# A change to a kernel

A Trainium2 kernel in Tile. Each change is traced through the code before it is run; then its result is given, and at the end why.

## The inputs

From the reference program:

~~~python
D_MODEL = 1024
BATCH = 1
SEQ = 1024
DEPTH = 1
CHUNK = 64
EPS = 1e-6
SSD_EXPAND = 2
SSD_INNER = SSD_EXPAND * D_MODEL
SSD_HEAD_DIM = 64
SSD_HEADS = SSD_INNER // SSD_HEAD_DIM
SSD_GROUPS = 4
SSD_HPG = SSD_HEADS // SSD_GROUPS
SSD_STATE = 128
SSD_CONV = 4
SSD_XBC = SSD_INNER + 2 * SSD_GROUPS * SSD_STATE
SCONV_DIM = D_MODEL
SCONV_K = 3
FFN_HIDDEN = ((8 * D_MODEL + 767) // 768) * 256
IN_SIZES = (SSD_INNER, SSD_XBC, SSD_HEADS, SCONV_DIM, SCONV_DIM, SCONV_DIM, D_MODEL, D_MODEL)
IN_DIM = sum(IN_SIZES)
IN_SPLITS = tuple(int(v) for v in np.cumsum(IN_SIZES)[:-1])
kernel_name = 'hybrid_ssd_shortconv_gated_block'
_drawn_inputs = setup_inputs
def setup_inputs(seed: int = 0) -> dict:
    key = jax.random.key(seed)
    ks = jax.random.split(key, 20)
    f32 = jnp.float32
    def nrm(k, shape, scale):
        return jax.random.normal(k, shape, f32) * scale
    x = jax.random.normal(ks[0], (BATCH, SEQ, D_MODEL), f32)
    dt_init = jnp.exp(jax.random.uniform(ks[5], (DEPTH, SSD_HEADS), f32, np.log(1e-3), np.log(1e-1)))
    dt_bias = dt_init + jnp.log(-jnp.expm1(-dt_init))
    return {
        'x': x,
        'norm_mix_w': 1.0 + nrm(ks[1], (DEPTH, D_MODEL), 0.05),
        'w_in': nrm(ks[2], (DEPTH, D_MODEL, IN_DIM), D_MODEL ** -0.5),
        'ssd_conv_w': nrm(ks[3], (DEPTH, SSD_CONV, SSD_XBC), SSD_CONV ** -0.5),
        'ssd_conv_b': nrm(ks[4], (DEPTH, SSD_XBC), 0.01),
        'dt_bias': dt_bias,
        'a_log': jnp.log(jax.random.uniform(ks[6], (DEPTH, SSD_HEADS), f32, 1.0, 16.0)),
        'd_skip': 1.0 + nrm(ks[7], (DEPTH, SSD_HEADS), 0.1),
        'ssd_norm_w': 1.0 + nrm(ks[8], (DEPTH, SSD_INNER), 0.05),
        'w_ssd_proj': nrm(ks[9], (DEPTH, SSD_INNER, D_MODEL), SSD_INNER ** -0.5),
        'sconv_w': nrm(ks[10], (DEPTH, SCONV_K, SCONV_DIM), SCONV_K ** -0.5),
        'w_sconv_proj': nrm(ks[11], (DEPTH, SCONV_DIM, D_MODEL), SCONV_DIM ** -0.5),
        'w_o': nrm(ks[12], (DEPTH, D_MODEL, D_MODEL), D_MODEL ** -0.5),
        'norm_ffn_w': 1.0 + nrm(ks[13], (DEPTH, D_MODEL), 0.05),
        'w_gate': nrm(ks[14], (DEPTH, D_MODEL, FFN_HIDDEN), D_MODEL ** -0.5),
        'w_up': nrm(ks[15], (DEPTH, D_MODEL, FFN_HIDDEN), D_MODEL ** -0.5),
        'w_down': nrm(ks[16], (DEPTH, FFN_HIDDEN, D_MODEL), FFN_HIDDEN ** -0.5),
        'final_norm_w': 1.0 + nrm(ks[17], (D_MODEL,), 0.05),
    }
def setup_inputs(seed=0):
    import zlib
    import numpy as np
    out = dict(_drawn_inputs(seed))
    spreads = {}
    factors = {'ssd_conv_b': 8.0}
    for name, (base, spread) in spreads.items():
        noise = np.random.default_rng([zlib.crc32(name.encode()), seed]).standard_normal(out[name].shape)
        drawn = base * np.exp(spread * noise) if base else spread * noise
        out[name] = __import__('jax').numpy.asarray(drawn.astype(out[name].dtype))
    for name, factor in factors.items():
        out[name] = (out[name] * factor).astype(out[name].dtype)
    return out
~~~

## The kernel

This version passes the check below. Parts that the changes do not touch are left out, as marked.

~~~python
from contextlib import ExitStack
import concourse.bass as bass
import concourse.tile as tile
from concourse import mybir
from concourse._compat import with_exitstack
from concourse.masks import make_identity, make_upper_triangular
F32 = mybir.dt.float32
F32R = mybir.dt.float32r
AF = mybir.ActivationFunctionType
ALU = mybir.AluOpType
P = 128
S = 1024
D = 1024
KT = D // P
NT = S // P
G = 4
HPG = 8
H = G * HPG
# ... lines 19 to 22 left out
C0 = B0 + G * NS
DT0 = C0 + G * NS
SB0 = DT0 + H
SC0 = SB0 + D
SX0 = SC0 + D
GA0 = SX0 + D
GB0 = GA0 + D
# ... lines 30 to 34 left out
def hybrid_block(ctx: ExitStack, tc: tile.TileContext, x, nmw, w_in, cw, cb, dtb, alog, dsk, snw,
                 wssd, scw, wsc, wo, nfw, wg, wu, wd, fnw, out):
# ... lines 37 to 41 left out
    cp = ctx.enter_context(tc.tile_pool(name="cp", bufs=1))
    pp = ctx.enter_context(tc.tile_pool(name="pp", bufs=NPAGES))
    sp = ctx.enter_context(tc.tile_pool(name="sp", bufs=2))
    sm = ctx.enter_context(tc.tile_pool(name="sm", bufs=8, space=bass.MemoryType.PSUM))
    dr = ctx.enter_context(tc.tile_pool(name="dr", bufs=1, space=bass.MemoryType.DRAM))
# ... lines 47 to 53 left out
        return sm.tile([P, 512], F32, tag="sm", name=nm(s))
    HB = (P, 2, 512)
    def split(src, s, shape, neg=False):
        hi = page(s + "h", shape, F32R)
        lo = page(s + "l", shape, F32R)
        if neg:
            nc.scalar.activation(hi, src, AF.Copy, scale=-1.0)
            nc.vector.scalar_tensor_tensor(lo, src, -1.0, hi.bitcast(F32), op0=ALU.mult, op1=ALU.subtract)
        else:
            nc.scalar.activation(hi, src, AF.Copy)
            nc.vector.tensor_sub(lo, src, hi.bitcast(F32))
# ... lines 65 to 90 left out
    def rows_sq_on(eng, acc, s):
        src, xn, ssq = acc
        i = len(xn)
        t, r = page(s + "n"), src[i]
# ... lines 95 to 99 left out
    def rows_acc(src, s):
        return src, [], sp.tile([P, len(src)], F32, tag="ssq", name=nm(s + "ss"))
    def rows_sq(src, s, engs="aaaa"):
        acc = rows_acc(src, s)
        for e in engs:
            rows_sq_on(e, acc, s)
        return acc
    def rows_scale(src, xn, ssq, act=(), pool=()):
        r = rstd_of(ssq, D, "n")
        for i in range(len(src)):
            if i in pool:
                nc.gpsimd.tensor_scalar(xn[i], src[i], r[:, i:i + 1], 1.0, op0=ALU.mult, op1=ALU.mult)
            elif i in act:
                nc.scalar.activation(xn[i], src[i], AF.Copy, scale=r[:, i:i + 1])
            else:
                nc.vector.tensor_scalar_mul(xn[i], src[i], r[:, i:i + 1])
        return xn
    def fill(rows, raw, half, wcol):
        for k in range(KT):
# ... lines 119 to 122 left out
            for i in range(4):
                nc.tensor.transpose(pt[:, i * P:(i + 1) * P], rows[i][:, k * P:(k + 1) * P], ident)
# ... lines 125 to 130 left out
    class Slab:
        def __init__(self, src, shape, s="w"):
            self.src, self.shape, self.s = src, shape, s
            self.st = self.hl = None
        def load(self):
            if self.st is None:
                self.st = page(self.s + "s", self.shape)
                nc.sync.dma_start(self.st, self.src)
        def split(self):
            if self.hl is None:
                self.load()
# ... lines 142 to 144 left out
    def wslab(w, c0, cols=P, r0=0):
        return Slab(w[r0:r0 + D, c0:c0 + cols].rearrange("(k p) f -> p k f", p=P), (P, KT, cols))
    def wrows(w, r0, n, c0, cols):
        return Slab(w[r0:r0 + n * P, c0:c0 + cols].rearrange("(k p) f -> p k f", p=P), (P, n, cols))
    side = []
    def pump(n=1):
        for _ in range(n):
            while side:
                try:
                    next(side[0])
# ... lines 155 to 161 left out
    def pump_aux():
        while aux:
            try:
                next(aux[0])
# ... lines 166 to 169 left out
    def run(jobs):
        slabs = [j[0] for j in jobs]
        for i, (slab, pe, ev) in enumerate(jobs):
            slab.split()
            for k in range(i + 1, min(i + 1 + LS, len(slabs))):
                slabs[k].split()
            for k in range(i + 1, min(i + 1 + LD, len(slabs))):
                slabs[k].load()
            wh, wl = slab.hl
            slab.hl = None
            ev(pe(wh, wl))
            del wh, wl
    def every(gen):
        for _ in gen:
            pass
    xt = [page("x") for _ in range(NT)]
    wdt_s = sp.tile([P, KT * H], F32, tag="eb", name="wdts").rearrange("p (k h) -> p k h", h=H)
    warm = cp.tile([P, 1], F32, name="warm")
    nc.scalar.activation(warm, epst, AF.Sqrt)
# ... lines 189 to 201 stand in the diff
    d2 = cp.tile([16, 2], F32, name="d2")
# ... lines 203 to 212 stand in the diff
    nmc = cols[:, 96:104]
    nfc = cols[:, 104:112]
    cbc = lambda i: cols[:, 112 + i:113 + i]
    snc = lambda i: cols[:, 136 + i:137 + i]
    scc = lambda k, i: cols[:, 152 + k * 8 + i:153 + k * 8 + i]
# ... lines 218 to 232 stand in the diff
    pac = cp.tile([P, NT, H], F32, name="pac")
    V = nc.vector
    def time_steps(ps):
        a = cp.tile([P, 1], F32, name="a")
        nc.scalar.activation(a, al, AF.Exp)
        V.tensor_scalar_mul(a, a, -1.0)
        t1, t2 = page("ts", (P, 4, 256)), page("ts", (P, 4, 256))
        u, e, r, q, ac = t1[:, 0], t1[:, 1], t1[:, 2], t1[:, 3], t2[:, 0]
        raw = page("tr", (H, S))
        for hf in range(2):
            nc.scalar.activation(raw[:, hf * 512:hf * 512 + 512], ps[hf][:H], AF.Identity, bias=dtbc)
        for i in range(4):
            nc.sync.dma_start(u[32 * i:32 * i + 32, :], raw[:, i * 256:i * 256 + 256])
        nc.gpsimd.memset(ac, 1.0)
# ... lines 247 to 252 stand in the diff
            V.tensor_scalar_add(r, e, 2.0)
            V.reciprocal(r, r)
            yield
            V.tensor_mul(e, e, r)
            V.tensor_mul(q, e, e)
            V.tensor_scalar_mul(r, q, 2.0 / 17)
            yield
            for n in (15, 13, 11, 9, 7, 5, 3):
                V.scalar_tensor_tensor(r, r, 2.0 / n, q, op0=ALU.add, op1=ALU.mult)
                if n in (11, 5):
                    yield
            V.scalar_tensor_tensor(r, r, 2.0, e, op0=ALU.add, op1=ALU.mult)
            V.scalar_tensor_tensor(u, u, 0.0, r, op0=ALU.max, op1=ALU.add)
            yield
            V.tensor_scalar_mul(e, u, a)
            V.tensor_tensor_scan(q, ac, e, 0.0, op0=ALU.mult, op1=ALU.add)
# ... lines 269 to 279 left out
            nc.scalar.activation(e, q, AF.Exp)
            keep(e_d, e)
            yield
            V.tensor_mul(r, r, u)
            yield
            for src, dst in ((u, dtt), (q, pac), (r, wdt)):
                pt = bank("tt")
                for c in range(2):
                    nc.tensor.transpose(pt[:, c * P:(c + 1) * P], src[:, c * P:(c + 1) * P], ident)
                for c in range(2):
                    nc.scalar.activation(dst.rearrange("p (q c) h -> p c q h", c=2)[:, c],
                                         pt[:, c * P:(c + 1) * P].rearrange("p (q h) -> p q h", h=H), AF.Copy)
            yield
        side.append(rest())
    halves, norms, kept = {}, [], {}
# ... lines 295 to 309 stand in the diff
    def prep(j):
        g, c = items[j]
        ab = bufs[j] = page("ab", (P, HPG, P))
        nc.sync.dma_start(ab.rearrange("p h l -> p (h l)"),
                          ac_d[c, g * HPG:g * HPG + HPG].rearrange("h l -> (h l)").partition_broadcast(P))
    def prep_eb(j):
        g, c = items[j]
        if c > 0:
            eb = bufs["e", j] = sp.tile([P, 4, P], F32, tag="eb", name=nm("eb"))
            for i in range(2):
                nc.sync.dma_start(eb[64 * i:64 * i + 64, :, :],
                                  e_d[c, g * HPG:g * HPG + HPG].rearrange("(r j) l -> j r l", j=2)[i].partition_broadcast(64))
    def prep2(j):
        g, c = items[j]
        ab = bufs[j]
# ... lines 325 to 386 left out
    def part2(j):
# ... lines 388 to 393 left out
        state = cur.get("state")
# ... lines 395 to 414 left out
        for r in range(4):
            for i in range(2):
                nc.tensor.matmul(pdg[64 * i:64 * i + 64, r * P:(r + 1) * P], xx[:, 0, 2 * r + i, :],
                                 ab[:, 2 * r + i, :], start=True, stop=True)
        if c > 0:
            V.tensor_add(t, t, pdg)
        for i in range(2):
            o = slice(i * 2 * P, i * 2 * P + 2 * P)
            src = (t if c > 0 else pdg)[:, o].rearrange("p (r l) -> p r l", l=P)
            V.tensor_add(y[i], y[i], src)
        if c % 4 == 3:
            norms.append(norm(g, c // 4, *cur.pop(j // 4)["y"]))
        if j + 2 < len(items):
            prep_eb(j + 2)
    def norm(g, hf, y0, y1):
# ... lines 430 to 437 stand in the diff
        yield
        for y, z in zip(ys, (zs, z)):
            nc.gpsimd.tensor_mul(y, y, z)
        yield
        yield
        sa, sb = page("sa", HB), page("sa", HB)
        nc.scalar.activation(sa, y0, AF.Square)
        nc.scalar.activation(sb, y1, AF.Square)
        yield
        V.tensor_add(sa, sa, sb)
        V.tensor_add(sa[:, 0], sa[:, 0], sa[:, 1])
        yield
        yield
        pq = bank("pq")
        for c in range(4):
            nc.tensor.matmul(pq[:, c:c + 1], sa[:, 0, c * P:(c + 1) * P], ones, start=True, stop=True)
        rs = rstd_of(pq[:, 0:4], INNER // G, "g")
        yield
        yield
        prt = bank("prt")
        nc.tensor.transpose(prt[:4, :P], rs, ident)
        rst = sp.tile([4, P], F32, tag="rst", name=nm("rst"))
        nc.scalar.activation(rst, prt[:4, :P], AF.Copy)
        rd_ = rs_d[2 * g + hf]
        nc.sync.dma_start(rd_, rst)
        rbc = page("rbc", (P, 512))
        nc.sync.dma_start(rbc, rd_.rearrange("c l -> (c l)").partition_broadcast(P))
        yield
        yield
        yield
# ... lines 468 to 477 stand in the diff
        b11, b21 = kept.pop(g)
        b12, b22 = ys
        t1, t2 = page("s1", HB), page("s2", HB)
        for t, a, b, f in ((t1, b11, b12, "T1"), (t2, t1, b22, "T2"), (b12, b12, b22, "T3"), (b21, b21, t2, "T4")):
            V.tensor_add(t, a, b)
            nc.sync.dma_start(yt_d[f][256 * g:256 * g + 256, :].rearrange("(k p) f -> p k f", p=P), t)
            yield
    def scans():
        def step_norms():
            for n in list(norms):
                if next(n, 0) == 0:
                    norms.remove(n)
        def one(f, j):
            f(j)
            step_norms()
# ... lines 493 to 503 left out
                one(part2, j - 1)
                yield
        one(part2, len(items) - 1)
        yield
        while norms:
            step_norms()
            yield
    def conv_silu(i):
        def f(u):
            acc = page("cv")
            nc.scalar.activation(acc, u, AF.Identity, bias=cbc(i), scale=cwc(3, i))
            yield
            for sh in (1, 2, 3):
                V.scalar_tensor_tensor(acc[:, sh:], u[:, :S - sh], cwc(3 - sh, i), acc[:, sh:],
                                       op0=ALU.mult, op1=ALU.add)
                if sh < 3:
# ... lines 520 to 532 stand in the diff
    def conv_sc(j):
        def f(u):
            held[j] = u
            return
            yield
        return f
    def conv_sx(j):
        def f(u):
            sc = held[j]
            V.tensor_mul(sc, u, sc)
            yield
            v = held[j] = page("v")
            nc.scalar.activation(v, sc, AF.Copy, scale=scc(2, j))
            yield
            for sh in (1, 2):
                V.scalar_tensor_tensor(v[:, sh:], sc[:, :S - sh], scc(2 - sh, j), v[:, sh:],
                                       op0=ALU.mult, op1=ALU.add)
                yield
        return f
    def conv_sb(j):
        def f(u):
            v = held.pop(j)
            V.tensor_mul(v, u, v)
            nc.sync.dma_start(v_d[j], v)
            yield
            if j in (5, 7):
                aux.append(v_sums(j - 5))
        return f
    def gate_raw(dst):
        hold = []
        def f(ps, hf):
            if hf == 0:
                hold.append(page("gt"))
            nc.scalar.activation(hold[0][:, hf * 512:hf * 512 + 512], ps, AF.Copy)
            if hf:
                nc.scalar.dma_start(dst, hold.pop())
# ... lines 569 to 571 left out
    B_OF = {1: "B11", 2: "B21", 3: "B22", 4: "T4", 5: "T1", 6: "T2", 7: "T3"}
# ... lines 573 to 577 left out
    def weight_sums(kind, d, pieces):
        for w1, r1, w2, r2, at, n in pieces:
            def blk_of(a, b):
                i, l = (a, b) if kind == "S" else (b, a)
                return ((w1, w2)[l - 1])[(r1, r2)[l - 1]:(r1, r2)[l - 1] + n, (i - 1) * 512:i * 512]
            f = [None] + [d[f"{kind}{i}"][at:at + n, :] for i in range(1, 5)]
            if kind == "S":
# ... lines 585 to 599 left out
    def weight_forms(s, kind, kh):
        return {f"{kind}{i}": dr.tile([kh * P, 576], F32, name=f"{s}_d{i}")[:, 0:512] for i in range(1, 5)}
    FU = FT // 2
    sc_d, ss_d = weight_forms("sc", "S", 4), weight_forms("ss", "S", 8)
    wo_d, w_d = weight_forms("wo", "T", 4), weight_forms("wd", "T", FU)
    vt_d, yt_d = weight_forms("vt", "T", 4), weight_forms("yt", "T", 8)
    def yk(l, k):
        return k // 2 * 4 + 2 * l + k % 2
    def v_sums(k):
        return weight_sums("T", vt_d, [(v_g[0], k * P, v_g[1], k * P, k * P, 256)])
    def all_weight_sums():
        yield from weight_sums("S", sc_d, [(wsc, a, wsc, 512 + a, a, 256) for a in (0, 256)])
        yield from weight_sums("S", ss_d, [(wssd, 512 * g, wssd, 512 * g + 256, 256 * g, 256) for g in range(G)])
        yield from weight_sums("T", wo_d, [(wo, a, wo, 512 + a, a, 256) for a in (0, 256)])
        yield from weight_sums("T", w_d, [(wd, a, wd, FU * P + a, a, n)
# ... lines 615 to 620 left out
    def wfrm(d, f, k, n):
        return lambda t: nc.sync.dma_start(t, d[f][k * P:(k + n) * P, :].rearrange("(k p) f -> p k f", p=P))
    class Chunk:
# ... lines 624 to 627 left out
        def load(self):
            self.raw = []
            for f, of, s in ((self.g.fa, A_OF, "ca"), (self.g.fb, B_OF, "cb")):
                src = f(of[self.n], self.k, self.w)
                if callable(src):
                    t = page(s, (P, self.w, 512))
                    src(t)
                    src = t
                self.raw.append(src)
# ... lines 637 to 644 left out
        def pe(self, m):
# ... lines 646 to 648 left out
            if self.k == 0 and n in (2, 5):
                if m == 0:
                    g.chain["d"] = []
                if m % 2 == 0:
                    g.chain["d"] += [bank("gd"), bank("gd")]
            o = self.bank(m)
            mo = slice(m * P, (m + 1) * P)
            (ah, al), (bh, bl) = self.ops
            for k in range(self.w):
                mmc(o, ah[:, k, mo], al[:, k, mo], bh[:, k, :], bl[:, k, :],
# ... lines 659 to 664 left out
    class Stream:
        def __init__(self, *gemms):
            self.chunks = [c for g in gemms for c in g.chunks]
            self.at = self.ld = self.sp = 0
        def ahead(self, loads, splits):
            while self.ld < min(loads, len(self.chunks)):
                self.chunks[self.ld].load()
                self.ld += 1
# ... lines 673 to 675 left out
        def step(self):
            c = self.chunks[self.at]
            self.at += 1
            self.ahead(self.at + 4, self.at + 2)
# ... lines 680 to 687 left out
    T = {}
    def put(name, pages):
        T[name] = []
        for pg in pages:
            T[name].append(split(pg, "t", HB))
            yield
    def half_b(name, k):
        h, l = T[name][k // 2]
        return h[:, k % 2, :], l[:, k % 2, :]
    class Pair:
# ... lines 698 to 701 left out
        def sums(self, what):
# ... lines 703 to 705 left out
            elif what == "S2":
                self.s2 = page("s2", (P, 4, P))
                V.tensor_sub(self.s2, x[:, 4:8], y[:, 0:4])
            elif what == "S1":
                V.tensor_add(x[:, 0:4], x[:, 0:4], x[:, 4:8])
            elif what == "S4":
# ... lines 712 to 715 left out
        def hi(self, what):
            if what in ("A1", "S4"):
                t = [page("wh", (P, KT, P), F32R), page("wl", (P, KT, P), F32R)]
# ... lines 719 to 731 left out
        def pe(self, n):
            ah, al = self.ops.pop(n)
# ... lines 734 to 738 left out
            for k in range(4):
                bh, bl = half_b(B_OF[n], k)
                mmc(o, ah[:, k], al[:, k], bh, bl, k == 0 and n in (1, 2, 5), k == 3 and n in (2, 3, 4))
        def ev(self, n):
# ... lines 743 to 746 left out
            elif n == 2:
                V.tensor_add(self.u1[:, lo], self.u1[:, lo], self.d)
            elif n == 6:
                nc.scalar.activation(self.u1[:, hi], self.b, AF.Copy)
            elif n == 5:
                self.u2 = page("u")
                nc.scalar.activation(self.u2[:, hi], self.d, AF.Copy)
            elif n == 7:
                V.tensor_add(self.u2[:, hi], self.u2[:, hi], self.b)
            elif n == 3:
# ... lines 757 to 764 left out
    x_pairs = [Pair(XBC0 + i * P, (conv_silu(i), conv_silu(i + 1))) for g in range(G)
# ... lines 766 to 781 left out
    slots = [(p, n) for n in (1, 2, 5, 6, 7, 3, 4) for p in first] + \
# ... lines 783 to 797 left out
    def load_pairs(n):
        while loaded[0] < min(n, len(pairs)):
            pairs[loaded[0]].y.load()
            pairs[loaded[0]].x.load()
# ... lines 802 to 807 left out
    def z_raw(i):
        def f(ps, hf):
            if hf == 0:
                z_held.append((i, page("gt")))
            nc.scalar.activation(z_held[-1][1][:, hf * 512:hf * 512 + 512], ps, AF.Copy)
            if hf and len(z_held) == 3:
                for k, t in z_held:
                    nc.scalar.activation(t, t, AF.Silu)
                    nc.scalar.dma_start(z_d[k], t)
                z_held.clear()
        return f
    direct = [(wslab(w_in, i * P), z_raw(i)) for i in range(10, 16)]
    for j in range(KT):
        direct += [(wslab(w_in, GA0 + j * P), gate_raw(ga_d[j])), (wslab(w_in, GB0 + j * P), gate_raw(gb_d[j]))]
    scan_steps = scans()
    turn, SCAN_STEPS = [0, 0], 2 * G * NT + 1
    def pump_scan(n=1):
        for _ in range(n):
            next(scan_steps, None)
    def direct_hi(slab):
        slab.load()
        slab.hl = page("wh", slab.shape, F32R), page("wl", slab.shape, F32R)
        nc.scalar.activation(slab.hl[0], slab.st, AF.Copy)
    def direct_lo(slab):
        V.tensor_sub(slab.hl[1], slab.st, slab.hl[0].bitcast(F32))
        slab.st = None
    def direct_tile(i):
        slab, ev = direct[i]
        wh, wl = slab.hl
        slab.hl = None
        for hf in range(2):
            ps = bank("pr")
            for k in range(KT):
# ... lines 841 to 850 stand in the diff
                    pump_aux()
                if i + 1 < len(direct) and (hf, k) == (0, 1):
                    direct_hi(direct[i + 1][0])
                if i + 1 < len(direct) and (hf, k) == (0, 7):
                    direct_lo(direct[i + 1][0])
                if i + 2 < len(direct) and (hf, k) == (0, 2):
                    direct[i + 2][0].load()
            ev(ps, hf)
    TO = {1: (0, 0), 2: (0, 0), 6: (0, 1), 5: (1, 1), 7: (1, 1), 3: (0, 1), 4: (1, 0)}
    class Merge:
        def __init__(self, gd, plus):
            self.gd, self.plus = gd, plus
            self.c, self.g = {}, {}
        def first(self, c):
            n = c.n
            if n not in (2, 7, 3, 4):
                return
# ... lines 868 to 875 stand in the diff
        def ev(self, n, m, o):
            i, j = TO[n]
            if n in (1, 6, 5) and m == 0:
                self.c[i, j] = [page("mc", HB) for _ in range(2)]
            if n == 4:
                t = self.g[i, j][m // 2]
                V.scalar_tensor_tensor(t[:, m % 2, :], t[:, m % 2, :], -1.0, o, op0=ALU.mult, op1=ALU.mult)
                self.c[i, j] = self.g[i, j]
            else:
                t = self.c[i, j][m // 2][:, m % 2, :]
                if n in (1, 6, 5):
                    nc.scalar.activation(t, o, AF.Copy, scale=1.0 if i == j else -1.0)
                else:
                    (V.tensor_add if i == j else V.tensor_sub)(t, t, o)
            if m == 3 and n in (2, 7, 3, 4):
                side.append(self.gated(n, i, j))
        def gated(self, n, i, j):
# ... lines 893 to 901 left out
            del self.g[i, j]
            if self.plus is not None:
                yield from self.sums(n)
        def sums(self, n):
            c = self.c
            if n == 3:
                c["S1"], c["S2"] = [page("s1", HB) for _ in range(2)], [page("s2", HB) for _ in range(2)]
                for p in range(2):
                    V.tensor_sub(c["S1"][p], c[0, 1][p], c[1, 1][p])
                    yield
                for p in range(2):
                    V.tensor_sub(c["S2"][p], c["S1"][p], c[0, 0][p])
                    yield
                c["S3"] = c[0, 1]
                for p in range(2):
                    V.tensor_sub(c[0, 1][p], c[0, 0][p], c[0, 1][p])
                    yield
            if n == 4:
                c["S4"] = [page("s4", HB) for _ in range(2)]
# ... lines 921 to 946 stand in the diff
    def fb_o(f, k, n):
        return wfrm(wo_d, f, k, n) if f[0] == "T" else blk(wo, 4 * (int(f[1]) - 1) + k, n, int(f[2]) - 1)
    h1 = [None] * NT
    hn = [None] * NT
    sq1 = cp.tile([P, NT, 2], F32, name="sq1")
    def ev_o(n, m, o):
        i, j = TO[n]
        t = 4 * i + m
        no = slice(j * 512, j * 512 + 512)
        (V.tensor_add if j else V.tensor_sub)(h1[t][:, no], h1[t][:, no], o)
        if n in (2, 3, 7, 4):
            if hn[t] is None:
                hn[t] = page("hn")
            nc.scalar.activation(hn[t][:, no], h1[t][:, no], AF.Square, accum_out=sq1[:, t, j:j + 1])
    def first_o(c):
# ... lines 962 to 965 left out
    def h1_rows(half, act):
# ... lines 967 to 969 left out
        rows = rows_scale([h1[t] for t in ts], [hn[t] for t in ts], s, act=act)
# ... lines 971 to 973 left out
        return rows
    gv = Gemm(4, fa_v, fb_v, ORDER, NEG_A, mv.ev, mv.first)
    gy = Gemm(8, fa_y, fb_y, ORDER, NEG_A, my.ev, my.first)
    go = Gemm(4, fa_o, fb_o, (1, 5, 6, 3, 2, 7, 4), NEG_B, ev_o, first_o)
    ms = Stream(gv, gy, go)
    h1_d = [dr.tile([P, D], F32, name=f"h1_d{i}") for i in range(NT)]
    u_d = [dr.tile([P, FU, 512], F32, name=f"u_d{i}") for i in range(7)]
    U_AT = {"A11": 0, "A12": 1, "A22": 2, "S1": 3, "S2": 4, "S3": 5, "S4": 6}
    def ffn_phase():
        T = {}
        nfn = cp.tile([P, KT], F32, name="nfn")
        V.tensor_scalar_mul(nfn, nfc, -1.0)
        def put(name, pages):
            T[name] = []
            for pg in pages:
                T[name].append(split(pg, "t", HB))
                yield
        def wcol(half, k):
            return (nfn if half == k // 4 else nfc)[:, k:k + 1]
        raw0, raw1 = ([], []), ([], [])
        def first_half():
# ... lines 995 to 997 left out
            yield from fill(rows0, raw0, 0, wcol)
            yield from put("B11", raw0[0])
            yield from put("B21", raw0[1])
        def second_half(rows):
            yield from fill(rows, raw1, 1, wcol)
            t1 = [page("t1", HB) for _ in range(2)]
            for k in range(2):
                V.tensor_add(t1[k], raw1[0][k], raw0[0][k])
# ... lines 1006 to 1008 left out
            raw0[0].clear()
            every(put("T2", t2))
            yield
            every(put("T1", t1))
# ... lines 1013 to 1015 left out
            every(put("T3", raw1[0]))
            yield
            every(put("B22", raw1[1]))
            yield
            for k in range(2):
                V.tensor_sub(raw0[1][k], raw0[1][k], t2[k])
            every(put("T4", raw0[1]))
            yield
        later = []
        def unit(u):
# ... lines 1026 to 1032 left out
            def load(f):
                t = raw[f] = page("ws", (P, 4, 2, P))
                first, second = MADE[f]
                for j, w in enumerate((wg, wu)):
                    nc.sync.dma_start(*block(first, t, j, w))
                if second in raw and second[0] == "S":
                    nc.gpsimd.dma_start(t, raw[second], accum_op=ALU.add)
                elif second is not None:
                    for j, w in enumerate((wg, wu)):
                        nc.gpsimd.dma_start(*block(second, t, j, w), accum_op=ALU.add)
            def prep(n):
                opd[n] = split(raw[A_OF[n]], "w", (P, 4, 2, P))
            def pe(n):
# ... lines 1046 to 1050 left out
                for m in range(2):
                    o = cur["b" if n in (1, 6, 7, 4) else "d"][m]
                    for k in range(4):
                        th, tl = T[B_OF[n]][k // 2]
# ... lines 1055 to 1059 left out
            def ev(n):
                b, d = cur.get("b"), cur.get("d")
# ... lines 1062 to 1065 left out
                elif n == 2:
# ... lines 1067 to 1071 left out
                elif n == 6:
# ... lines 1073 to 1075 left out
                elif n == 5:
# ... lines 1077 to 1079 left out
                elif n == 7:
# ... lines 1081 to 1084 left out
                elif n == 3:
# ... lines 1086 to 1110 left out
            return [(lambda n=n: prep(n), lambda n=n: pe(n), lambda n=n: ev(n)) for n in ORDER], load
# ... lines 1112 to 1137 left out
        weights, rows = early_weights(), first_half()
        while ms.at < len(ms.chunks):
            c = ms.step()
            pump(2)
            if c.n in (6, 3) or c.n == 2:
                next(weights, None)
            for _ in range({(7, 0): 2, (7, 2): 4, (4, 0): 6, (4, 2): 2}.get((c.n, c.k), 0)):
                next(rows, None)
        every(weights)
        every(rows)
# ... lines 1148 to 1154 left out
        for _ in range(4):
            next(gen, None)
        steps[1][2]()
        for _ in range(4):
            next(gen, None)
        steps[7][1]()
        steps[7][2]()
        next(gen, None)
        steps[8][1]()
        next(gen, None)
        steps[8][2]()
        for s in range(2, 6):
            steps[s][1]()
            steps[s][2]()
            next(gen, None)
# ... lines 1170 to 1172 left out
        every(gen)
# ... lines 1174 to 1178 left out
        def fb_d(f, k, n):
            return wfrm(w_d, f, k, n) if f[0] == "T" else blk(wd, FU * (int(f[1]) - 1) + k, n, int(f[2]) - 1)
# ... lines 1181 to 1205 left out
        def finish(ms):
            s = sp.tile([P, len(ms), 1], F32, tag="fss", name=nm("fss"))
            V.tensor_add(s, sq[:, ms[0]:ms[-1] + 1, 0:1], sq[:, ms[0]:ms[-1] + 1, 1:2])
            return rstd2_of(s.rearrange("p a b -> p (a b)"), D, "f")
# ... lines 1210 to 1228 left out
        for i, (_, pe, ev) in enumerate(rest):
            load_to(14 + i)
            while later and next(later[0], 0) == 0:
# ... lines 1232 to 1238 left out
        for gen in later:
            every(gen)
        fb.append(page("fb"))
        while ds.at < len(ds.chunks) - 3:
            q = ds.at
# ... lines 1244 to 1258 left out
        tail = ds.chunks[ds.at:]
# ... lines 1260 to 1271 left out
    first[0].y.load()
    more_loads()
    for p in first[1:]:
        p.y.load()
    nc.sync.dma_start(wdt_s, w_in[:, DT0:DT0 + H].rearrange("(k p) f -> p k f", p=P))
    for p in first:
        p.x.load()
# ... lines 1279 to 1281 left out
    def wdt_split():
        for d in range(2):
            t = sp.tile([P, 512], F32R, tag="st", name=nm("wdt"))
            wdt_hl.append(t[:, 0:KT * H].rearrange("p (k h) -> p k h", h=H))
        nc.scalar.activation(wdt_hl[0], wdt_s, AF.Copy)
        V.tensor_sub(wdt_hl[1], wdt_s, wdt_hl[0].bitcast(F32))
    def steps_pe(hf, part):
        wh, wl = wdt_hl
        if part == 0:
            steps_ps.append(bank("ts"))
        names = ((("B11",), ("B21",)), (("B11", "T1"), ("B22",)))[hf][part]
        todo = [(n, k) for n in names for k in range(4)]
        for j, (n, k) in enumerate(todo):
            bh, bl = half_b(n, k)
            kw = 4 * part + k
            mmc(steps_ps[hf][:H], wh[:, kw, :], wl[:, kw, :], bh, bl, j == 0 and part == 0,
                j == len(todo) - 1 and part == 1)
    a0 = rows_sq(xt[0:4], "x", "avav")
    a1 = rows_acc(xt[4:8], "x")
    del xt
    pc = bank("pc")
# ... lines 1303 to 1309 stand in the diff
        pt = turned[k] = bank("pt")
        for i in range(4):
            nc.tensor.transpose(pt[:, i * P:(i + 1) * P], rows[i][:, k * P:(k + 1) * P], ident)
    def turned_out(raw, k):
        if k % 2 == 0:
            raw[k // 4].append(page("br", HB))
        o, pt = raw[k // 4][-1][:, k % 2, :], turned.pop(k)
        if k % 2 == 0:
            nc.scalar.activation(o, pt, AF.Copy, scale=nmc[:, k:k + 1])
        else:
            V.tensor_scalar_mul(o, pt, nmc[:, k:k + 1])
    p0, p1, p2 = first
    for k in range(4):
        turn_rows(r0, k)
    turned_out(raw0, 0)
    turned_out(raw0, 1)
    p0.hi("A1")
    turned_out(raw0, 2)
    turned_out(raw0, 3)
    p0.lo("A1")
    for k in range(4, 8):
        turn_rows(r0, k)
    every(put("B11", raw0[0]))
    p0.pe(1)
    wdt_split()
    steps_pe(0, 0)
    rows_sq_on("v", a1, "x")
    rows_sq_on("a", a1, "x")
    p1.hi("A1")
    p1.lo("A1")
    p1.pe(1)
    rows_sq_on("v", a1, "x")
    rows_sq_on("a", a1, "x")
    p0.ev(1)
    p2.hi("A1")
    p2.lo("A1")
# ... lines 1346 to 1354 stand in the diff
        V.tensor_scalar_mul(v3, v3, -1.0)
    del a0, r0
    def second_half():
        t1, t2 = [[page("t1", HB) for _ in range(2)] for _ in range(2)]
        for k in range(KT):
            if k % 2 == 0:
                raw1[k // 4].append(page("br", HB))
            turn_rows(r1, k)
            pt = turned.pop(k)
            o = k % 4 // 2, k % 2
            nc.scalar.activation(raw1[k // 4][o[0]][:, o[1], :], pt, AF.Copy, scale=nmc[:, k:k + 1])
            less = (raw0[0] if k < 4 else t1)[o[0]][:, o[1], :]
            V.scalar_tensor_tensor((t1, t2)[k // 4][o[0]][:, o[1], :], pt, nmc[:, k:k + 1], less,
                                   op0=ALU.mult, op1=ALU.subtract)
            if k == 3:
                raw0[0].clear()
                for j in range(2):
                    nc.sync.dma_start(b12_d[j], raw1[0][j])
                every(put("T1", t1))
            yield
        every(put("T2", t2))
        yield
        every(put("B22", raw1[1]))
# ... lines 1378 to 1380 left out
        every(put("T3", raw1[0]))
# ... lines 1382 to 1384 left out
        for k in range(2):
            V.tensor_sub(raw0[1][k], raw0[1][k], t2[k])
        every(put("T4", raw0[1]))
        raw0[1].clear()
# ... lines 1389 to 1391 left out
    for i in range(7 * NF):
# ... lines 1393 to 1395 left out
        for _ in range(turns.get(i, 0)):
            next(gen, None)
# ... lines 1398 to 1405 left out
    every(gen)
    def d_skip_columns():
        V.tensor_copy(rd, d2.unsqueeze(2).to_broadcast([16, 2, 64]))
        pd2 = bank("pd2")
        nc.tensor.transpose(pd2[:, 0:16], rd.rearrange("a b c -> a (b c)"), ident[:16, :16])
        V.tensor_copy(cols[:, 176:192], pd2[:, 0:16])
    sums = all_weight_sums()
    n_slots = len(slots)
    for i in range(7 * NF, n_slots):
        slot(i)
        if i == 7 * NF + 4:
            time_steps(steps_ps)
            del steps_ps[:]
        if i == 7 * NF + 14:
            d_skip_columns()
        make(i)
        load_pairs((i + 11) // 7 + 1)
        pump()
        if i % 3 == 0:
            next(sums, None)
# ... lines 1426 to 1463 stand in the diff
_INS = ['x', 'norm_mix_w', 'w_in', 'ssd_conv_w', 'ssd_conv_b', 'dt_bias', 'a_log', 'd_skip', 'ssd_norm_w',
        'w_ssd_proj', 'sconv_w', 'w_sconv_proj', 'w_o', 'norm_ffn_w', 'w_gate', 'w_up', 'w_down', 'final_norm_w']
_OUTS = [((1, 1024, 1024), 'float32')]
def kernel(**inputs):
    import numpy as _np
    import concourse.bacc as _bacc
    import concourse.tile as _tile
    from concourse import mybir as _mybir
    from concourse.bass_utils import run_bass_kernel_spmd as _run
    nc = _bacc.Bacc("TRN2", target_bir_lowering=False, num_devices=1)
    arrays, args = {}, []
    for name in _INS:
        a = _np.ascontiguousarray(inputs[name])
        arrays[f"in_{name}_dram"] = a
        args.append(nc.dram_tensor(f"in_{name}_dram", a.shape, _mybir.dt.from_np(a.dtype), kind="ExternalInput").ap())
# ... lines 1479 to 1485 left out
~~~

## The check

Each version is built for the chip and then run in the instruction-level simulator with its race detector on. The run must end, and the outputs must be finite and agree with the reference within bounds. A version can fail by a data race, a semaphore race, a deadlock, NaN or inf, wrong values, a read of memory that it has not written, or a refusal by the build. The simulator fills memory that was never written with NaN and refuses most reads of bytes that still belong to an earlier tile. Tile gives a tile its slot at its first write; tiles of one tag take their slots in the order in which the code first writes them, while other ready work may be reordered; a deadlock over slots is found when the kernel is built.

## Change 1, to the kernel above

~~~diff
--- before.py
+++ after.py
@@ -189,13 +189,13 @@
     for i in range(4):
         nc.sync.dma_start(xt[i], x[i * P:(i + 1) * P, :])
     ra = cp.tile([96, P], F32, name="ra")
-    nc.scalar.dma_start(ra, cw[0].rearrange("k (i p) -> (k i) p", p=P))
+    nc.gpsimd.dma_start(ra, cw[0].rearrange("k (i p) -> (k i) p", p=P))
     rb = cp.tile([80, P], F32, name="rb")
-    nc.scalar.dma_start(rb[0:8, :], nmw.rearrange("o (i p) -> (o i) p", p=P))
-    nc.scalar.dma_start(rb[8:16, :], nfw.rearrange("o (i p) -> (o i) p", p=P))
-    nc.scalar.dma_start(rb[16:40, :], cb.rearrange("o (i p) -> (o i) p", p=P))
-    nc.scalar.dma_start(rb[40:56, :], snw.rearrange("o (i p) -> (o i) p", p=P))
-    nc.scalar.dma_start(rb[56:80, :], scw[0].rearrange("k (i p) -> (k i) p", p=P))
+    nc.gpsimd.dma_start(rb[0:8, :], nmw.rearrange("o (i p) -> (o i) p", p=P))
+    nc.gpsimd.dma_start(rb[8:16, :], nfw.rearrange("o (i p) -> (o i) p", p=P))
+    nc.gpsimd.dma_start(rb[16:40, :], cb.rearrange("o (i p) -> (o i) p", p=P))
+    nc.gpsimd.dma_start(rb[40:56, :], snw.rearrange("o (i p) -> (o i) p", p=P))
+    nc.gpsimd.dma_start(rb[56:80, :], scw[0].rearrange("k (i p) -> (k i) p", p=P))
     def more_loads():
         for i in range(4, NT):
             nc.sync.dma_start(xt[i], x[i * P:(i + 1) * P, :])
@@ -203,10 +203,10 @@
     dtbc = cp.tile([H, 1], F32, name="dtbc")
     al = cp.tile([P, 1], F32, name="al")
     def small_loads():
-        nc.sync.dma_start(d2, dsk.rearrange("o (i j) -> (o i) j", j=2))
-        nc.sync.dma_start(dtbc, dtb.rearrange("o h -> h o"))
+        nc.gpsimd.dma_start(d2, dsk.rearrange("o (i j) -> (o i) j", j=2))
+        nc.gpsimd.dma_start(dtbc, dtb.rearrange("o h -> h o"))
         for q in range(4):
-            nc.sync.dma_start(al[32 * q:32 * q + 32, :], alog.rearrange("o h -> h o"))
+            nc.gpsimd.dma_start(al[32 * q:32 * q + 32, :], alog.rearrange("o h -> h o"))
     rd = cp.tile([16, 2, 64], F32, name="rd")
     cols = cp.tile([P, 192], F32, name="cols")
     cwc = lambda k, i: cols[:, k * 24 + i:k * 24 + i + 1]
@@ -218,15 +218,18 @@
     dkc = lambda i: cols[:, 176 + i:177 + i]
     ac_d = dr.tile([NT, H, P], F32, name="ac_d")
     e_d = dr.tile([NT, H, P], F32, name="e_d")
-    xbc_d = [dr.tile([P, S], F32, name=f"xbc_d{i}") for i in range(24)]
-    z_d = [dr.tile([P, S], F32, name=f"z_d{i}") for i in range(16)]
+    xbc_g = [dr.tile([6 * P, S], F32, name=f"xbc_g{i}") for i in range(G)]
+    z_g = [dr.tile([512, S], F32, name=f"z_g{i}") for i in range(G)]
+    z_d = [z_g[i // 4][i % 4 * P:i % 4 * P + P, :] for i in range(16)]
     b12_d = dr.tile([2, P, 2, 512], F32, name="b12_d")
     y_g = [dr.tile([512, S], F32, name=f"y_g{i}") for i in range(G)]
     v_g = [dr.tile([512, S], F32, name=f"v_g{i}") for i in range(2)]
-    y_d = [y_g[i // 4][i % 4 * P:i % 4 * P + P, :] for i in range(16)]
+    xbc_d = [xbc_g[i // 4][(2 + i % 4) * P:(3 + i % 4) * P, :] for i in range(16)] + \
+        [xbc_g[i % 4][i // 4 % 2 * P:i // 4 % 2 * P + P, :] for i in range(16, 24)]
     v_d = [v_g[i // 4][i % 4 * P:i % 4 * P + P, :] for i in range(KT)]
-    ga_d = [dr.tile([P, S], F32, name=f"ga_d{i}") for i in range(KT)]
-    gb_d = [dr.tile([P, S], F32, name=f"gb_d{i}") for i in range(KT)]
+    ga_a, gb_a = dr.tile([D, S], F32, name="ga_a"), dr.tile([D, S], F32, name="gb_a")
+    ga_d = [ga_a[i * P:i * P + P, :] for i in range(KT)]
+    gb_d = [gb_a[i * P:i * P + P, :] for i in range(KT)]
     rs_d = [dr.tile([4, P], F32, name=f"rs_d{i}") for i in range(2 * G)]
     dtt = cp.tile([P, NT, H], F32, name="dtt")
     wdt = cp.tile([P, NT, H], F32, name="wdt")
@@ -247,6 +250,8 @@
         nc.gpsimd.memset(ac.rearrange("h (c l) -> h c l", l=P)[:, :, 0:1], 0.0)
         def rest():
             yield
+            yield
+            yield
             V.scalar_tensor_tensor(e, u, -1.0, u, op0=ALU.mult, op1=ALU.max)
             nc.scalar.activation(e, e, AF.Exp, scale=-1.0)
             yield
@@ -295,15 +300,13 @@
     def want(i, part):
         if i < 2 * G:
             g, o = i // 2, i % 2 * 512
-            bcx = [xbc_d[16 + g], xbc_d[20 + g]] + xbc_d[4 * g:4 * g + 4]
             if part < 2:
                 t = page("bc", (P, 4, 256))
-                for j in range(4):
-                    nc.sync.dma_start(t[:, j, :], bcx[j][:, o + part * 256:o + part * 256 + 256])
+                src = xbc_g[g][0:512, o + part * 256:o + part * 256 + 256]
             else:
                 t = page("x1", HB)
-                for j in range(2):
-                    nc.sync.dma_start(t[:, j, :], bcx[4 + j][:, o:o + 512])
+                src = xbc_g[g][512:768, o:o + 512]
+            nc.sync.dma_start(t, src.rearrange("(j p) l -> p j l", p=P))
             halves[i, part] = t
     items = [(g, c) for g in range(G) for c in range(NT)]
     bufs, cur = {}, {}
@@ -430,8 +433,7 @@
         ys, o = (y0, y1), slice(hf * 512, hf * 512 + 512)
         for i in range(2):
             z = page("z", HB)
-            for r in range(2):
-                nc.sync.dma_start(z[:, r, :], z_d[4 * g + 2 * i + r][:, o])
+            nc.sync.dma_start(z, z_g[g][256 * i:256 * i + 256, o].rearrange("(r p) l -> p r l", p=P))
             if i == 0:
                 zs = z
         yield
@@ -468,10 +470,11 @@
         for r in range(4):
             z = ys[r // 2][:, r % 2]
             V.scalar_tensor_tensor(z, z, snc(4 * g + r), rbc, op0=ALU.mult, op1=ALU.mult)
-            if hf == 0 or r > 1:
-                nc.sync.dma_start(y_d[4 * g + r][:, o], z)
             if r % 2:
                 yield
+                if hf == 0 or r > 1:
+                    nc.sync.dma_start(y_g[g][128 * (r - 1):128 * (r + 1), o].rearrange("(r p) l -> p r l", p=P),
+                                      ys[r // 2])
         if hf == 0:
             kept[g] = ys
             return
@@ -520,13 +523,13 @@
                     yield
             del u
             nc.scalar.activation(acc, acc, AF.Silu)
-            nc.sync.dma_start(xbc_d[i], acc)
+            nc.scalar.dma_start(xbc_d[i], acc)
             yield
         return f
     def silu_z(i):
         def f(u):
             nc.scalar.activation(u, u, AF.Silu)
-            nc.sync.dma_start(z_d[i], u)
+            nc.scalar.dma_start(z_d[i], u)
             yield
         return f
     held = {}
@@ -841,10 +844,8 @@
                 bh, bl = half_b(f"B{k // 4 + 1}{hf + 1}", k % 4)
                 mm3(ps, wh[:, k, :], wl[:, k, :], bh, bl, k == 0, k == KT - 1)
                 turn[0] += 1
-                due = turn[0] * SCAN_STEPS // (len(direct) * 2 * KT - 30)
-                if turn[0] > len(direct) * 2 * KT - 30:
-                    pump_scan(turn[0] % 3 == 0)
-                elif due > turn[1]:
+                due = turn[0] * SCAN_STEPS // (len(direct) * 2 * KT - 4)
+                if due > turn[1]:
                     turn[1] = due
                     pump_scan()
                 if k % 8 == 5:
@@ -868,8 +869,8 @@
             i, j = TO[n]
             if c.k == 0:
                 self.g[i, j] = [page("gt", HB) for _ in range(2)]
-                for m in range(4):
-                    nc.sync.dma_start(self.g[i, j][m // 2][:, m % 2, :], self.gd[4 * i + m][:, j * 512:j * 512 + 512])
+                for m in range(2):
+                    cols_of(self.gd[512 * i + 256 * m:512 * i + 256 * m + 256, :], j, 2)(self.g[i, j][m])
             if c.k == 2:
                 for t in self.g[i, j]:
                     nc.scalar.activation(t, t, AF.Sigmoid)
@@ -921,26 +922,24 @@
                 for p in range(2):
                     V.tensor_add(c["S4"][p], c[1, 0][p], c["S2"][p])
                     yield
-    mv = Merge(gb_d, None)
-    my = Merge(ga_d, mv.c)
+    mv = Merge(gb_a, None)
+    my = Merge(ga_a, mv.c)
     def a_raw(w, at):
         return lambda f, k, n: blk(w, at(int(f[2]) - 1, k), n, int(f[1]) - 1)
     def fa_v(f, k, n):
         return wfrm(sc_d, f, k, n) if f[0] == "S" else a_raw(wsc, lambda l, k: 4 * l + k)(f, k, n)
     def fa_y(f, k, n):
         return wfrm(ss_d, f, k, n) if f[0] == "S" else a_raw(wssd, yk)(f, k, n)
-    def act_blk(d, at):
-        def f(f, k, n):
-            l, j = int(f[1]) - 1, int(f[2]) - 1
-            def ld(t):
-                for i in range(n):
-                    nc.sync.dma_start(t[:, i, :], d[at(l, k) + i][:, j * 512:j * 512 + 512])
-            return ld
-        return f
+    def cols_of(rows, j, n):
+        return lambda t: nc.sync.dma_start(t, rows[:, j * 512:j * 512 + 512].rearrange("(k p) l -> p k l", p=P))
     def fb_v(f, k, n):
-        return wfrm(vt_d, f, k, n) if f[0] == "T" else act_blk(v_d, lambda l, k: 4 * l + k)(f, k, n)
+        if f[0] == "T":
+            return wfrm(vt_d, f, k, n)
+        return cols_of(v_g[int(f[1]) - 1][k * P:(k + n) * P, :], int(f[2]) - 1, n)
     def fb_y(f, k, n):
-        return wfrm(yt_d, f, k, n) if f[0] == "T" else act_blk(y_d, yk)(f, k, n)
+        if f[0] == "T":
+            return wfrm(yt_d, f, k, n)
+        return cols_of(y_g[k // 2][256 * (int(f[1]) - 1):256 * int(f[1]), :], int(f[2]) - 1, n)
     A_IN_C = {"A11": (0, 0), "A12": (1, 0), "A22": (1, 1)}
     def fa_o(f, k, n, now=False):
         return my.c[A_IN_C.get(f, f)][k // 2] if now else None
@@ -1303,7 +1302,7 @@
     nc.tensor.transpose(pc[:, 0:96], ra, ident[:96, :96])
     nc.tensor.transpose(pc[:, 96:176], rb, ident[:80, :80])
     nc.vector.tensor_copy(cols[:, 0:176], pc[:, 0:176])
-    r0 = rows_scale(*a0, act=(2,), pool=(3,))
+    r0 = rows_scale(*a0, act=(3,))
     raw0, raw1 = ([], []), ([], [])
     turned = {}
     def turn_rows(rows, k):
@@ -1346,9 +1345,9 @@
     p2.pe(1)
     for k in range(4, 8):
         turned_out(raw0, k)
+    every(put("B21", raw0[1]))
+    r1 = rows_scale(*a1, act=(3,))
     p1.ev(1)
-    every(put("B21", raw0[1]))
-    r1 = rows_scale(*a1, act=(2,), pool=(3,))
     p2.ev(1)
     for c0, n, m in ((136, 4, 2), (152, 8, 4)):
         v3 = cols[:, c0:c0 + (16 if c0 == 136 else 24)].rearrange("p (a b) -> p a b", b=n)[:, :, 0:m]
@@ -1426,38 +1425,34 @@
         if i % 3 == 1:
             pump_aux()
         left = n_slots - 1 - i
-        if left == 6:
-            direct[0][0].load()
-        if left == 8:
-            pump_scan()
-        if left == 2:
-            direct[1][0].load()
-            direct_hi(direct[0][0])
-            del T["T2"]
-            b12_put = put("B12", b12)
-            next(b12_put)
+        if left in (4, 3, 2):
+            del T[{4: "T2", 3: "T1", 2: "T3"}[left]]
         if left == 9:
             b12 = [page("br", HB) for _ in range(2)]
             for k in range(2):
                 nc.sync.dma_start(b12[k], b12_d[k])
-        if left == 1:
-            every(b12_put)
+        if left == 7:
+            direct[0][0].load()
+        if left == 4:
+            every(put("B12", b12))
+        if left == 3:
+            direct_hi(direct[0][0])
+            direct[1][0].load()
+        if left == 2:
             direct_lo(direct[0][0])
             pump_scan()
     every(sums)
-    for f in ("T1", "T3", "T4"):
-        del T[f]
-    del b12
+    del T["T4"], b12
     for i in range(len(direct)):
         ms.ahead(i - len(direct) + 4, i - len(direct) + 2)
         direct_tile(i)
-    every(scan_steps)
     T.clear()
     while ms.at < len(gv.chunks) + len(gy.chunks):
         if ms.at == len(gv.chunks) + 3:
             while aux:
                 pump_aux()
         ms.step()
+        pump_scan(2)
         pump(2)
         pump_aux()
     ffn_phase()
~~~

### Trace

1. Hunks in order.
 - Constant loads `ra`, `rb`, `d2`, `dtbc`, `al` move to the gpsimd queue.
 - `xbc_g`, `z_g`, `ga_a` and `gb_a` replace per-tile DRAM tensors; `y_d` goes.
 - `rest()` gains two yields.
 - `want`, the `z` load and the `y` store become single strided DMAs; the `y` store moves behind the `yield`.
 - `xbc_d` and `z_d` stores move to the scalar queue.
 - The scan pacing divisor becomes `- 4`.
 - `Merge.first`, `fb_v`, `fb_y` use `cols_of`; `act_blk` goes.
 - `rows_scale` loses its `pool` rows; `put("B21")` and `r1` move before `p1.ev(1)`.
 - At the end of the slots, `T` deletions and `direct` preparations move; `every(scan_steps)` becomes `pump_scan(2)` per `ms.step()`.

2. Constant loads. Each is a plain fp32 DRAM to SBUF copy without cast or transpose. The Trainium skill ties transpose to the hardware path, while accumulate and cast need GpSimd; a plain copy is legal on either. Row ranges 0:8, 8:16, 16:40, 40:56, 56:80 still cover all 80 rows of `rb`. The transposes into `pc` consume `ra` and `rb` through tile accesses, so the queue change only moves a tracked dependency.

3. Does `xbc_d` name the right rows? For i=0: `xbc_g[0]` rows 256:384. For i=7: `xbc_g[1]` rows 640:768. For i=16: `xbc_g[0]`, 16//4%2=0, rows 0:128. For i=19: group 3, rows 0:128. For i=20: group 0, 5%2=1, rows 128:256. For i=23: group 3, rows 128:256. The old list was `[16+g, 20+g, 4g..4g+3]`. The new rows 0:512 are its first four blocks and 512:768 its last two, and `"(j p) l -> p j l"` gives [128,4,256] and [128,2,512], matching `t`. Every row has exactly one writer.

4. `z_g`: z tile 4g+2i+r sits at rows (2i+r)*128 of group g, and the read takes 256i:256i+256. For g=2, i=1, r=1 that is tile 11, rows 384:512. Equal. Tiles 10 to 15 come from `z_raw`, stored after direct tiles 2 and 5. Group 2's first norm follows item 19, near scan step 40, which is turn about 214, direct tile 13. Written earlier in the code.

5. `y` store. At r=1 the rows are 0:256, at r=3 256:512, both of shape [P,2,512] from `ys[r//2]`. Could the delayed store meet changed data? After the r=1 yield the loop touches only `ys[1]`. After the r=3 yield the store is issued before `kept[g] = ys` or the T sums. For hf=1 the condition `r > 1` stores only rows 256:512, as B12 is not read. The in-place change of `b12` or `b21` follows later in program order, and Tile tracks the WAR.

6. `fb_y` with k=6, f="B21": the old `yk(1,6)` = 12+2 = 14, tiles 14 and 15, that is `y_g[3]` rows 256:512. New: `y_g[3][256:512]`. For k=0, f="B11": rows 0:256. `fb_v` for B22, k=2: `v_g[1]` rows 256:512, the old tiles 6 and 7. `Merge.first` for i=1, m=1: rows 768:1024, tiles 6 and 7. `mv` gets `gb_a`, `my` gets `ga_a`, as before. `cols_of` is bound before any `first` call. In printed lines nothing still uses `y_d` or `act_blk`; left-out lines are not visible.

7. Does the scan finish before `gy` reads `yt_d`? `len(direct)` = 6+16 = 22, so 352 turns; SCAN_STEPS = 65. First trip due = 0; at turn 6, 390//348 = 1; at 348 due is 65. That gives 65 pumps plus the one at `left == 2`, 66 in all. Lines 493 to 503 are hidden, but 65 is about two yields per item plus the last `part2`. So the last norm gets its first `next` near pump 64 to 66.
 Its yields: 2 after z, 4 after the mul, 5 squares, 7 adds, 9 `pq`, 12 `rbc`, 14 the multiplies, 18 the T sums. T4 is stored in `next` 18, about pump 80 to 82, hence 14 to 16 pumps into the merge loop, by step 8.

8. When is the first group-3 operand loaded? Chunks look two tiles wide (`c.k == 2`, `k // 2`), so `gv` has 14 chunks and `gy` 28. `self.ahead(self.at + 4, ...)` reaches the first `gy` chunk at step 11, and k=6, group 3, at step 14. The store precedes that by several steps. The last hf=0 norm is done long before. No unwritten read appears.

9. PSUM is the sharper question: the pool has 8 banks. The merge GEMM keeps a b chain of 4 and takes 4 more at n=2 and n=5. The norm now asks for `pq` and `prt` in this phase. `pq` comes in `next` 8, ms pump 4 to 6, step 2 or 3; `prt` in `next` 10, pump 6 to 8, step 3 or 4. In an order starting 1, 2, step 3 is n=2, k=0, and all 8 banks may be held when `pq` asks.
 Does the release depend on `pq`? The d banks need step 4's matmuls and the n=2 adds. `self.ahead(self.at + 4, self.at + 2)` at step 3 has already split five chunks, so step 4's operand pages were first written before `pq` and before `rbc`. Those matmuls are ready work that can go ahead of the waiting one, and the target `self.c[0,0]` exists. The banks free, `pq` proceeds. The next d request is step 7, after `prt`. A cycle would need `rbc` to precede operand pages of the chain that frees the banks; the count does not place it there.

10. Pages in that loop. The 16 pages of four B blocks come free around `T.clear()`, before the first step, while the surviving norms hold about six. Later the merge holds far more of its own. The NPAGES total cannot be formed.

11. Slot tail. If the last pair runs 1,2,6,5,7,3,4, then left=4 is n=6 (T2), left=3 n=5 (T1), left=2 n=7 (T3): each deletion follows its last use, and T4 lasts to the end. `slots` beyond `first` is left out, but the deletions suit that order. `put("B12")` needs four pages, just freed by T2. At left=3, `direct_hi` and a load take three against T1's four. `b12` was loaded at left=9. `direct_lo(direct[0][0])` at left=2 follows its `direct_hi`.

12. `rest()` is delayed by two pumps, while the first scan pump has moved later, from left=8 to left=2, so `ac_d` and `e_d` keep a wide lead. `put("B21")` follows all of `turned_out` 4 to 7; `r1` follows four `rows_sq_on` calls. Neither takes a PSUM bank in printed lines. Row 2 goes to Vector by default, row 3 to ScalarE; all values are kept.

13. Weighing: row maps agree everywhere, and writers precede readers. The riskiest new access is the last norm's `pq`/`prt` among the merge's eight banks, closed by the two-chunk split lead in `self.ahead(self.at + 4, self.at + 2)`; the first group-3 operand read is closed by `pump_scan(2)` finishing about step 8 against step 14. A slot deadlock from hidden page counts remains the main doubt. The forecast is a pass.

Verdict before the run: it passes the check (chance of passing: 83 in 100).

### Result

The version deadlocked.

~~~text
DeadlockException: Deadlock detected!
Tile pq_1283_8330 (needed by I-8331, InstMatmult from kernel.py::455) is waiting for a slot of tag 'sm' of pool 'sm' (bufs=8); all of that tag's slots are held by gb_1254_8193, gb_1255_8200, gb_1256_8207, gb_1257_8214, gd_1279_8298, gd_1280_8299, gd_1281_8312, gd_1282_8313.
If the tiles on a line above must be live at the same time, raise bufs= for their tag or give some of them another tag.
  line 1477, in kernel: with _tile.TileContext(nc) as tc:
~~~

## Trying a fix

The message: `pq_1283_8330`, the bank of the norm's ones matmul I-8331, waits while four `gb` and four `gd` tiles hold all eight `sm` slots. Step 9 counted this clash but took the `gd` banks to come free ahead of `pq`; the build found no such order. `g.chain["d"]` opens two banks at m=0 (8298, 8299) and two at m=2 (8312, 8313). Their adds, and likely the list's reset in the n=5 chunk, come in code after the pump that asks for `pq`. That pump is the change's `pump_scan(2)`, replacing `every(scan_steps)` before the loop. The repair must let the last norm pass `pq` and `prt` before `gb` opens. `pq` comes after the third step, so in pump 5 or 6, and `prt` two later: eight pumps cover both.

~~~diff
--- before.py
+++ after.py
@@ -1448,4 +1448,5 @@
         direct_tile(i)
     T.clear()
+    pump_scan(8)
     while ms.at < len(gv.chunks) + len(gy.chunks):
         if ms.at == len(gv.chunks) + 3:
~~~

Eight pumps after `T.clear()` carry the last norm through `pq`, `prt` and the `rbc` load while the merge holds no bank. What remains, the multiplies, the `y` store and the T sums, needs no PSUM and stays overlapped through `pump_scan(2)`, now ending several steps earlier. The risk is pages: `ys`, `kept[3]`, `rbc`, `s1` and `s2` live beside the first merge chunks, with NPAGES unseen. The sixteen pages that come free around `T.clear()` weigh for a pass. Chance of passing: 77 in 100.

The patched version passed the check.

The run confirms that asking for `pq` and `prt` before the merge opens its banks clears this deadlock, and that the pages suffice; it does not settle why no `gd` bank came free. The reset `g.chain["d"] = []` is printed, but it gives no bank back: a tile's release depends on its accessors, here the matmuls and the adds. Nor did the norm have to pass before `gb` opens: by the count, four slots are still free until the `gd` banks open, so passing `pq` and `prt` before those would do. The patch cures the fault for the check; it was not run on a chip. It gives up the overlap of eight scan pumps with the merge.

## Why change 1 failed

The deciding rule is the check's: a deadlock over slots is found when the kernel is built, and here all eight `sm` slots were held and none came free for a ninth tile. Why no `gd` bank came free is not printed: the later n=2 matmuls may have been held behind the waiting one. Before the change, `every(scan_steps)` finished the norms ahead of this loop.

On a chip. The build stops while the instructions are being ordered, so no program exists and nothing reaches a chip.

The trace in hindsight. Step 9 went wrong. It found the exact place, "all 8 banks may be held when `pq` asks", then closed it with "Those matmuls are ready work that can go ahead of the waiting one". Having operands split by `self.ahead(self.at + 4, self.at + 2)` shows only that the data can be ready. No printed line makes the chunk that frees `gd` run before an earlier-written matmul that waits for a slot, and step 13 then rested the pass on that.

The printed code gave the warning: `bufs=8` against the step's own count of four `b` and four `d` banks, and six pumps by the end of the third step against its estimate of 4 to 6 for `pq`. Step 9's claim that a cycle would need `rbc` to precede operand pages was false too, and step 13's main doubt, page counts, was misplaced: the message names only the tag `sm`.

To carry over. When work that takes PSUM banks is moved into a loop whose accumulation chains can hold every bank, count the banks at each step, and do not count on matmuls written later to free one for a matmul already waiting.
